# A change to a kernel

A Trainium2 kernel in raw Bass for eight cores. Each change is traced through the code before it is run; then its result is given, and at the end why.

## The inputs

From the reference program:

~~~python
D_MODEL = 1024
BATCH = 4
SEQ = 4096
DEPTH = 1
HEAD_DIM = 64
MIX_WIDTH = D_MODEL
NSA_WIDTH = MIX_WIDTH // 2
DSA_WIDTH = MIX_WIDTH - NSA_WIDTH
NSA_HEADS = NSA_WIDTH // HEAD_DIM
NSA_KV_HEADS = 2
NSA_KV_W = NSA_KV_HEADS * HEAD_DIM
DSA_HEADS = DSA_WIDTH // HEAD_DIM
DSA_KV_HEADS = 2
DSA_KV_W = DSA_KV_HEADS * HEAD_DIM
IDX_HEADS = 4
IDX_DIM = 64
CMP_BLOCK = 32
CMP_STRIDE = 16
CMP_HIDDEN = 256
SEL_BLOCK = 64
SEL_TOPN = 16
WINDOW = 512
DSA_TOPK_MAX = 256
ROPE_THETA = 10000.0
EPS = 1e-6
Q_BLOCK = 128
SEL_Q_BLOCK = 64
NEG = -1e30
FORCE = 1e6
ATTN_SCALE = HEAD_DIM ** -0.5
IN_WIDTHS = (NSA_WIDTH, NSA_KV_W, NSA_KV_W, NSA_KV_W, NSA_KV_W, NSA_KV_W, NSA_KV_W,
             3 * NSA_HEADS, NSA_WIDTH,
             DSA_WIDTH, DSA_KV_W, DSA_KV_W, IDX_HEADS * IDX_DIM, IDX_DIM, IDX_HEADS, DSA_WIDTH)
IN_COLS = sum(IN_WIDTHS)
def setup_inputs(seed: int = 0) -> dict:
    key = jax.random.key(seed)
    k = jax.random.split(key, 18)
    L = DEPTH
    Dh = HEAD_DIM
    def nrm(kk, shape, scale):
        return jax.random.normal(kk, shape, jnp.float32) * scale
    def gain(kk, n):
        return 1.0 + 0.01 * jax.random.normal(kk, (L, n), jnp.float32)
    return {
        "x": nrm(k[0], (BATCH, SEQ, D_MODEL), 1.0),
        "norm_gain": gain(k[1], D_MODEL),
        "w_in": nrm(k[2], (L, D_MODEL, IN_COLS), D_MODEL ** -0.5),
        "nsa_q_gain": gain(k[3], Dh),
        "nsa_kc_gain": gain(k[4], Dh),
        "nsa_ks_gain": gain(k[5], Dh),
        "nsa_kw_gain": gain(k[6], Dh),
        "cmp_pe_k": nrm(k[7], (L, CMP_BLOCK, Dh), 0.1),
        "cmp_k_w1": nrm(k[8], (L, CMP_BLOCK * Dh, CMP_HIDDEN), (CMP_BLOCK * Dh) ** -0.5),
        "cmp_k_b1": nrm(k[9], (L, CMP_HIDDEN), 0.01),
        "cmp_k_w2": nrm(k[10], (L, CMP_HIDDEN, Dh), CMP_HIDDEN ** -0.5),
        "cmp_pe_v": nrm(k[11], (L, CMP_BLOCK, Dh), 0.1),
        "cmp_v_w1": nrm(k[12], (L, CMP_BLOCK * Dh, CMP_HIDDEN), (CMP_BLOCK * Dh) ** -0.5),
        "cmp_v_b1": nrm(k[13], (L, CMP_HIDDEN), 0.01),
        "cmp_v_w2": nrm(k[14], (L, CMP_HIDDEN, Dh), CMP_HIDDEN ** -0.5),
        "dsa_q_gain": gain(k[15], Dh),
        "dsa_k_gain": gain(k[16], Dh),
        "w_out": nrm(k[17], (L, MIX_WIDTH, D_MODEL), MIX_WIDTH ** -0.5),
    }
~~~

## The kernel

This version passes the check below. Parts that the changes do not touch are left out, as marked.

~~~python
import numpy as np
import ml_dtypes
from contextlib import ExitStack
import concourse.bass as bass
import concourse.mybir as mybir
from concourse.bass_utils import run_bass_kernel_spmd
F32 = mybir.dt.float32
BF16 = mybir.dt.bfloat16
U8 = mybir.dt.uint8
ALU = mybir.AluOpType
AF = mybir.ActivationFunctionType
AX = mybir.AxisListType
S_LEN = 4096
NT = 32
# ... lines 15 to 35 left out
    STEPS.extend((kind, i, kt) for kt in kts)
# ... lines 37 to 41 left out
for i_ in range(NQ):
    add_call("dsa", i_, range(2 * i_ + 2))
    add_call("sel", i_, range(2 * i_ + 2))
    if i_ + 1 < NQ:
        add_local(i_ + 1)
MIX_APART = 2
TANH_FROM = 7
FILL = {}
def put(s, *piece):
    FILL.setdefault(s, []).append(piece)
def spread(pieces, lo, hi):
    n = len(pieces)
    for k, piece in enumerate(pieces):
        put(lo + (k * (hi - lo + 1)) // n, *piece)
def front_pieces(j):
# ... lines 57 to 71 stand in the diff
    s0 = d0 + n_
    last_ = max(s0 + n_ - 3, d0 + 1)
    nxt_ = i_ + 1 < NQ
    put(d0 - 1 if i_ == 0 else d0 + max(0, min(7, n_ - 3)), "nsT", i_, 0, 1)
    at_ = d0
# ... lines 77 to 83 stand in the diff
    if nxt_:
        first_ += [("qT", i_ + 1, w, 1) for w in range(2)]
    if i_ + 2 < NQ:
        a_, b_ = front_pieces(i_ + 2)
        if i_ >= MIX_APART:
            b_.insert(4, ("mxT", i_ - 1, 0, 1))
        elif i_ >= 1:
            a_.insert(0, ("mxT", i_ - 1, 0, 1))
        second_ += a_ + b_ + [("qiT", i_ + 2, 0, 1)]
    elif i_ >= 1:
        second_.append(("mxT", i_ - 1, 0, 1))
    if i_ >= 1:
        second_ += [("out", i_ - 1, h, half) for h in range(2) for half in range(2)]
    mid_ = min(last_, at_ + 2)
    if first_:
        spread(first_, at_, mid_)
# ... lines 100 to 104 left out
def job_of(kind, j, w, half):
    return (kind, j, w, half) if kind == "idx" else (kind, j, 0) if kind == "z" else (kind, j, w)
def number_jobs():
# ... lines 108 to 113 left out
    for kind, j, w, half in order:
        key = job_of(kind, j, w, half)
        if key in JOB:
            continue
        JOB[key] = len(JOB)
        if kind in ("idx", "z"):
            BEFORE[key] = [k for k in in_bank if k]
            in_bank = [key, key]
            bank = 1
        else:
            bank = 1 - bank
            BANK[key] = bank
            BEFORE[key] = [k for k in (in_bank[bank],) if k]
            in_bank[bank] = key
number_jobs()
PAIR = {}
READ = {}
n_ = 0
for key_ in JOB:
    if key_[0] == "idx":
# ... lines 134 to 136 left out
    READ[key_] = n_
def build():
    nc = bass.Bass("TRN2", target_bir_lowering=False)
    def din(name, shape, dt=F32):
        return nc.dram_tensor(name, list(shape), dt, kind="ExternalInput").ap()
# ... lines 142 to 148 left out
    gq_d = din("gq", [128, 2, 128])
# ... lines 150 to 164 left out
    with ExitStack() as es:
        def sbuf(stack, name, shape, dt=F32):
            return stack.enter_context(nc.sbuf_tensor("s_" + name, list(shape), dt))
        def psum(name, shape, dt=F32):
            return es.enter_context(nc.psum_tensor("p_" + name, list(shape), dt))
        def sem(name):
            return es.enter_context(nc.semaphore(name))
        i4 = sbuf(es, "i4", [128, 512], BF16)
        ident = i4[:, 0:128]
        mab = sbuf(es, "mab", [128, 256], BF16)
        winneg = sbuf(es, "winneg", [128, 2, 128], BF16)
        gq = sbuf(es, "gq", [128, 2, 128])
        KT = sbuf(es, "KT", [128, 4, S_LEN], BF16)
        Vaug = sbuf(es, "Vaug", [128, NT, 3, 2, 65], BF16)
        KcT = sbuf(es, "KcT", [128, 256], BF16)
# ... lines 180 to 186 stand in the diff
        PB = [PP[0][:, 0, :], PP[0][:, 1, :], PP[1][:, 0, :], PP[1][:, 1, :], OO[:, 0, :], OO[:, 1, :]]
        FT = [FF[:, k, :].bitcast(BF16).rearrange("p (a b) -> p a b", b=128) for k in range(2)]
        T0, T1 = FT
        KcP = OO[:, 1, :].bitcast(BF16)[:, 768:1024].rearrange("p (a b) -> p a b", b=128)
        st_b = sbuf(es, "st1b", [128, 4])
        G = [sbuf(es, "G%d" % k, [128, 24]) for k in range(3)]
        wi = [sbuf(es, "wi%d" % k, [128, 4]) for k in range(2)]
        with ExitStack() as es1:
            xt_a = [sbuf(es1, "xta%d" % k, [128, 1024]) for k in range(3)]
            xn_a = [sbuf(es1, "xna%d" % k, [128, 1024], BF16) for k in range(2)]
            hT_a = [sbuf(es1, "hTa%d" % k, [128, 8, 128], BF16) for k in range(2)]
            kbuf = [sbuf(es1, "kbufa%d" % k, [128, 8, 64]) for k in range(2)]
            ktmp_a = sbuf(es1, "ktmpa", [128, 8, 64])
            ktmp2_a = sbuf(es1, "ktmp2a", [128, 8, 64])
            krot = [sbuf(es1, "krota%d" % k, [128, 8, 64], BF16) for k in range(2)]
            cs_a = [sbuf(es1, "csa%d" % k, [128, 128]) for k in range(2)]
            gk = sbuf(es1, "gk", [128, 6, 64])
            st_a = [sbuf(es1, "st1a%d" % k, [128, 4]) for k in range(2)]
            kst = [sbuf(es1, "ksta%d" % k, [128, 8]) for k in range(2)]
# ... lines 206 to 212 stand in the diff
            cbias = sbuf(es1, "cbias", [128, 4])
            b1s = sbuf(es1, "b1s", [128, 4])
            w2f = sbuf(es1, "w2f", [128, 2, 2, 64])
            w2b = sbuf(es1, "w2b", [128, 2, 2, 64], BF16)
            pef = sbuf(es1, "pef", [128, 2, 32])
            peb = sbuf(es1, "peb", [128, 2, 32], BF16)
            ovl = sbuf(es1, "ovl", [128, 2, 64], BF16)
# ... lines 220 to 226 stand in the diff
        xt = sbuf(es, "xt", [128, 1024])
        kq = [sbuf(es, "kq%d" % w, [128, 8, 64]) for w in range(2)]
        kqi = sbuf(es, "kqi", [128, 4, 64])
        QnT = [sbuf(es, "QnT%d" % k, [128, 4, 128], BF16) for k in range(2)]
        QdT = [sbuf(es, "QdT%d" % k, [128, 4, 128], BF16) for k in range(2)]
        xh = sbuf(es, "xhb", [128, 2048], BF16)
        xn_b = xh[:, 0:1024]
        hT_b = xh[:, 1024:2048].rearrange("p (a b) -> p a b", b=128)
        zt = xh[:].bitcast(F32)
        ktmp_b = sbuf(es, "ktmpb", [128, 8, 64])
        ktmp2_b = sbuf(es, "ktmp2b", [128, 8, 64])
        gcs = sbuf(es, "gcs", [128, 2, 128])
        qr = [sbuf(es, "qr%d" % w, [128, 4, 2, 64], BF16) for w in range(2)]
        qirot = sbuf(es, "qirot", [128, 4, 64], BF16)
        QiT = sbuf(es, "QiT", [128, 2, 128], BF16)
        cs_b = sbuf(es, "csb", [128, 128])
        qrs = sbuf(es, "qrs", [128, 2, 8])
        mhalf = sbuf(es, "mhalf", [128, 8])
        Zs = [sbuf(es, "Zs0", [128, 1024], BF16)]
        with ExitStack() as es3:
            kc = sbuf(es3, "kc", [128, 2, 2, 64])
            kct = sbuf(es3, "kct", [128, 2, 2, 64])
# ... lines 249 to 294 left out
        d_cs2 = sem("d_cs2")
# ... lines 296 to 347 left out
        p_F = sem("p_F")
        a_F = sem("a_F")
        v_cA = sem("v_cA")
        g_xn = sem("g_xn")
        g_qi = sem("g_qi")
        g_qr = sem("g_qr")
        v_cB = sem("v_cB")
        g_ord = sem("g_ord")
        g_A = sem("g_A")
        v_R = sem("v_R")
# ... lines 358 to 363 stand in the diff
        def stage_rows(dst, src, ncols, rows, gain=False):
            nch = (ncols + 599) // 600
            cw = (ncols + nch - 1) // nch
            for r in rows:
                for c in range(nch):
                    c0, c1 = c * cw, min((c + 1) * cw, ncols)
                    staged.append((dst(r, c0, c1), src(r, c0, c1), c1 - c0, r if gain else None))
        def w1_dst(kv):
            return lambda r, c0, c1: w1[kv][:, r * 4:(r + 1) * 4, :].rearrange("p a b -> p (a b)")[:, c0:c1]
        def w1_src(kv):
            return lambda r, c0, c1: w1_d[kv, :, r * 4:(r + 1) * 4, :].rearrange("p a b -> p (a b)")[:, c0:c1]
        stage_rows(lambda r, c0, c1: wKb[:, r, c0:c1], lambda r, c0, c1: wK_d[:, r, c0:c1], 1088, (6, 7), True)
# ... lines 376 to 384 stand in the diff
            if n < N_WK:
                e.wait_ge(v_cast, n + 1)
            elif n < N_LOOP:
                e.wait_ge(g_cast, n + 1 - N_WK)
            else:
                e.wait_ge(v_cast, N_WK + n + 1 - N_LOOP)
        def projections_done(e):
            e.wait_ge(p_mR, NT)
            e.wait_ge(v_kr, NT)
            e.wait_ge(a_kstd, NT)
            e.wait_ge(g_k2, NT)
        def compressed_done(e):
            e.wait_ge(p_cmpo, 2)
            e.wait_ge(p_kT, NT)
# ... lines 399 to 401 left out
            e.wait_ge(v_KT, NT)
            e.wait_ge(v_cb, 2)
            cast_done(e, N_ALL - 1)
            e.wait_ge(g_vc, 2)
            e.wait_ge(g_c1, 2)
        block = es.enter_context(nc.Block())
        @block.sync
        def _(e):
            def stage_in(n):
                dst, src, w, _ = staged[n]
                if n >= 3:
                    cast_done(e, n - 3)
# ... lines 414 to 435 left out
            for dst, src in ((gk[:], gk_d[:, 0:384].rearrange("p (a b) -> p a b", b=64)), (mab[:], mab_d[:, :]),
                             (winneg[:], win_d[:, :, :]), (gq[:], gq_d[:, :, :])):
# ... lines 438 to 444 left out
            for t in range(NT):
                if t + 4 < NT:
# ... lines 447 to 449 left out
                if t >= 1 and t + 1 < NT:
                    load_cs(t + 1)
                if t == 0:
                    stage_in(N_WK)
                stage_in(N_WK + 2 * t + 1)
            def load_x2(j):
                if j >= 1:
                    e.wait_ge(g_xn, j)
                    e.wait_ge(d_x2, 16 * j)
                if j > TANH_FROM:
# ... lines 460 to 466 stand in the diff
            def load_masks(i):
                if i >= 1:
                    e.wait_ge(p_sc, END["cmp", i - 1])
                    e.wait_ge(d_cmpneg, 16 * i)
                e.dma_start(out=cmpneg[:], in_=cmpneg_d[i * 128:(i + 1) * 128, :]).then_inc(d_cmpneg, 16)
                if i >= 1:
                    e.wait_ge(v_nsel, 2 * (i - 1) + 2)
                    e.wait_ge(d_tab, 16 * i)
                e.dma_start(out=tab[:], in_=tab_d[i * 128:(i + 1) * 128, :]).then_inc(d_tab, 16)
            def load_residual(i):
                if i >= 1:
                    e.wait_ge(d_y, 16 * i)
                e.dma_start(out=xr[:], in_=x_own[i * 128:(i + 1) * 128, :]).then_inc(d_res, 16)
            def store(i):
                e.wait_ge(v_out, 2 * i + 2)
                e.dma_start(out=y[i * 128:(i + 1) * 128, :], in_=xr[:]).then_inc(d_y, 16)
            e.wait_ge(a_xn1, NT)
            e.wait_ge(a_sq, NT)
            load_x2(0)
            for n in range(N_LOOP, N_LOOP + 3):
                stage_in(n)
            projections_done(e)
# ... lines 489 to 500 stand in the diff
            load_residual(0)
            load_x2(2)
            load_cs2(2)
            for i in range(NQ):
                if i >= 2:
                    store(i - 2)
                    load_residual(i - 1)
                if i < NQ - 1:
                    load_masks(i + 1)
                if i + 3 < NQ:
                    load_x2(i + 3)
                if i + 3 < NQ:
                    load_cs2(i + 3)
# ... lines 514 to 518 left out
        def _(e):
# ... lines 520 to 530 left out
            def project(t):
# ... lines 532 to 536 left out
                for c in range(8):
                    m = mm(PB[bA][:, 0:448], hT_a[k][:, c, :], wKb[:, c, 0:448], c == 0, c == 7)
# ... lines 539 to 541 left out
                for c in range(8):
                    m = mm(PB[bC][:, 0:384], hT_a[k][:, c, :], wKb[:, c, 704:1088], c == 0, c == 7)
# ... lines 544 to 546 left out
                for kv in range(2):
                    for c in range(8):
                        m = mm(PB[bR][:, kv * 128:(kv + 1) * 128], wKb[:, c, 448 + kv * 128:576 + kv * 128], hT_a[k][:, c, :],
# ... lines 550 to 560 left out
            cast_done(e, N_WK - 1)
            e.wait_ge(v_wK, 4)
            e.wait_ge(g_wK, 2)
            for t in range(NT):
                if t + 1 < NT:
                    x_transpose(t + 1)
                project(t)
                if t >= 2:
                    key_transpose(t - 2)
            def position_bias(kv):
                if kv == 0:
                    cast_done(e, N_WK + 15)
# ... lines 573 to 579 stand in the diff
                    for l in range(32):
                        m = mm(OO[:, 0, n:n + 1], w1[kv][0:64, l, hh * 128:(hh + 1) * 128], peb[0:64, kv, l:l + 1], l == 0, l == 31)
                m.then_inc(p_bias, 1)
            def hidden(kv, hh):
                if kv == 0:
                    e.wait_ge(a_kbuf, NT)
                    e.wait_ge(a_V, NT)
                    e.wait_ge(a_raw, NT)
                else:
                    e.wait_ge(a_hid, hh + 1)
                for l in range(32):
# ... lines 591 to 595 left out
            def compress_out(kv):
                e.wait_ge(a_hid, 2 * kv + 2)
                e.wait_ge(v_cb, kv + 1)
                if kv == 0:
                    e.wait_ge(a_raw, NT)
# ... lines 601 to 613 left out
            def bank_free(key):
                for before in BEFORE[key]:
                    if before[0] == "out":
                        e.wait_ge(v_out, 2 * before[1] + before[2] + 1)
                    else:
                        e.wait_ge(a_F, READ[before])
            def transpose_job(key, srcs):
                bank_free(key)
                for c, src in enumerate(srcs):
                    m = tr(FT[BANK[key]][:, c, :], src)
                m.then_inc(p_F, 1)
            def project_job(key, half, lhs, rhs, c0, n, parts):
                bank = BANK[key]
                if half == 0 or parts == 1:
                    bank_free(key)
                k0, k1 = (0, 8) if parts == 1 else (4 * half, 4 * half + 4)
# ... lines 630 to 633 left out
            def silu_job(j, w, half):
                if (w, half) == (0, 0):
                    bank_free(("z", j, 0))
                for kc in range(4 * half, 4 * half + 4):
                    m = mm(FF[:, w, :], hT_b[:, kc, :], wQb[:, kc, 1024 * w + 512:1024 * w + 1024], kc == 0, kc == 7)
                if (w, half) == (1, 1):
                    m.then_inc(p_F, 1)
            def index_job(key):
                _, j, ch, pair = key
                w = min(512, nkeys(j) - ch * 512)
                bank_free(key)
                e.wait_ge(a_F, READ["qiT", j, 0])
                for h in range(2):
                    rows = slice(64 * h, 64 * h + 64)
                    m = mm(FF[:, h, 0:w], QiT[rows, pair, :], KT[rows, 3, ch * 512:ch * 512 + w], True, True)
                m.then_inc(p_F, 1)
            def piece(kind, j, w, half):
                if kind == "xT":
                    e.wait_ge(g_xn, j + 1)
                    transpose_job((kind, j, w), [xn_b[:, c * 128:(c + 1) * 128] for c in range(8)])
                elif kind == "qi":
# ... lines 655 to 660 stand in the diff
                elif kind == "qiT":
                    e.wait_ge(g_qi, j)
                    transpose_job((kind, j, w), [qirot[:].rearrange("p h d -> p (h d)")[:, c * 128:(c + 1) * 128] for c in range(2)])
                elif kind == "nsT":
                    e.wait_ge(v_nsel, 2 * j + 2)
                    transpose_job((kind, j, w), [nsel[:].rearrange("p g b -> p (g b)")])
                elif kind == "qT":
                    e.wait_ge(g_qr, 2 * j + w + 1)
                    transpose_job((kind, j, w), [qr[w][:, r, :, :].rearrange("p g d -> p (g d)") for r in range(4)])
                elif kind == "mxT":
                    e.wait_ge(g_mix, j + 1)
                    transpose_job((kind, j, w), [mixed[:, c * 128:(c + 1) * 128] for c in range(8)])
                elif kind == "out":
                    e.wait_ge(a_F, READ["mxT", j, 0])
                    project_job((kind, j, w), half, mixT, wOb, 512 * w, 512, 2)
                else:
                    index_job((kind, j, w, half))
            def qk(s):
# ... lines 679 to 682 left out
                if kind == "cmp":
                    e.wait_ge(d_cmpneg, 16 * (i + 1))
                    e.wait_ge(a_F, READ["qT", i, 0])
                    keys, Q = KcT[:, ks], QnT[i % 2]
                    masks = [[(cmpneg[:, ks], i4[:])]] * 2
                elif kind == "win":
# ... lines 689 to 693 left out
                elif kind == "dsa":
                    e.wait_ge(v_negd, i + 1)
                    e.wait_ge(a_F, READ["qT", i, 1])
                    keys, Q = KT[:, 2, ks], QdT[i % 2]
                    masks = [[(negd[:, ks], i4[:])]] * 2
                else:
                    e.wait_ge(d_e4, 16)
                    e.wait_ge(a_F, READ["nsT", i, 0])
# ... lines 702 to 734 left out
            for kind, j, w, half in OPENING:
                if kind == "bias":
                    position_bias(j)
                elif kind == "hid":
                    hidden(j, w)
                elif kind == "key":
                    key_transpose(j)
                elif kind == "cmpo":
                    compress_out(j)
                elif kind == "kct":
                    compressed_key_transpose()
# ... lines 746 to 752 stand in the diff
            e.wait_ge(d_const, N_CONST)
            qk(0)
            qk(1)
            for s in range(len(STEPS)):
                if s + 2 < len(STEPS):
                    qk(s + 2)
                pv(s)
                for p in FILL.get(s, ()):
                    piece(*p)
            for p in EPILOGUE:
                piece(*p)
        @block.scalar
        def _(e):
            def act(out, in_, func, **kw):
                return e.activation(out=out, in_=in_, func=func, **kw)
            def rms(t):
# ... lines 769 to 774 left out
                act(st_a[k][:, 1:2], st_a[k][:, 0:1], AF.Sqrt, scale=1.0 / 1024.0, bias=epsb[:, 0:1]).then_inc(a_rms, 1)
# ... lines 776 to 792 left out
            def key_std(t):
                k = t % 2
                e.wait_ge(v_kss, t + 1)
                act(kst2[k][:, 0:6], kst[k][:, 0:6], AF.Sqrt, scale=1.0 / 64.0, bias=epsb[:, 0:1]).then_inc(a_kstd, 1)
# ... lines 797 to 811 left out
            cast_done(e, N_WK - 1)
            e.wait_ge(v_wK, 4)
            e.wait_ge(g_wK, 2)
            for t in range(NT):
                if t + 1 < NT:
                    copy_hT(t + 1)
                read_keys(t)
                if t + 2 < NT:
# ... lines 820 to 823 left out
                if t + 3 < NT:
                    rms(t + 3)
            def read_hidden(kv, hh):
# ... lines 827 to 830 left out
                act(hidT[:, hh, :, 0:255], PP[hh][:, :, 0:255], AF.Silu, bias=cbias[:, kv * 2 + hh:kv * 2 + hh + 1]).then_inc(a_hid, 1)
# ... lines 832 to 837 left out
            def compressed_key_std():
                e.wait_ge(v_kcs, 1)
                act(kcst[:, 1, :], kcst[:, 0, :], AF.Ln, scale=1.0 / 64.0, bias=epsb[:, 0:1]).then_inc(a_kcs, 1)
# ... lines 841 to 845 left out
            def x_front(j):
                e.wait_ge(d_x2, 16 * (j + 1))
                if j >= 1:
                    e.wait_ge(p_F, JOB["xT", j - 1, 0] + 1)
# ... lines 850 to 852 left out
            def read_out_job(key):
                kind, j, w = key[0:3]
                e.wait_ge(p_F, JOB[key] + 1)
                if kind == "idx":
                    m, n = PAIR[key[1:]], min(512, nkeys(j) - w * 512)
# ... lines 858 to 860 left out
                    act(RR[m % 2][:, :, 0:n], FF[:, :, 0:n], AF.Relu).then_inc(a_F, 1)
                    return
                if kind == "z" and j >= TANH_FROM:
                    act(zt.rearrange("p (a b) -> p a b", b=512), FF[:], AF.Tanh, scale=0.5)
                    e.wait_ge(g_xn, j + 1)
                    act(xt[:].rearrange("p (a b) -> p a b", b=512), FF[:], AF.Copy, scale=0.5).then_inc(a_F, 1)
                    return
                if kind == "z":
                    if j >= 3:
                        e.wait_ge(g_mix, j - 2)
                    act(Zs[j % 3][:].rearrange("p (a b) -> p a b", b=512), FF[:], AF.Silu).then_inc(a_F, 1)
                    return
                T, B = FT[BANK[key]], FF[:, BANK[key], :]
                if kind == "xT":
                    act(hT_b, T, AF.Copy).then_inc(a_F, 1)
                elif kind == "qi":
                    if j >= 2:
                        e.wait_ge(g_qi, j - 1)
# ... lines 879 to 883 left out
                    act(wi[j % 2][:], B[:, 280:284], AF.Copy).then_inc(a_F, 1)
                elif kind == "q":
                    if j >= 1:
                        e.wait_ge(g_qr, 2 * (j - 1) + w + 1)
                    act(kq[w][:].rearrange("p a b -> p (a b)"), B, AF.Copy).then_inc(a_F, 1)
                elif kind == "qiT":
                    act(QiT[:], T[:, 0:2, :], AF.Copy).then_inc(a_F, 1)
                elif kind == "nsT":
                    if j >= 1:
                        e.wait_ge(p_sc, END["sel", j - 1])
                    act(nselT[:], T[:, 0:1, :].to_broadcast([128, 4, 128]), AF.Copy).then_inc(a_F, 1)
                elif kind == "qT":
                    if j >= 2:
                        e.wait_ge(p_sc, END["dsa" if w else "sel", j - 2])
                    act(QT[w][j % 2][:], T[:, 0:4, :], AF.Copy).then_inc(a_F, 1)
                elif kind == "mxT":
                    act(mixT[:], T, AF.Copy).then_inc(a_F, 1)
            def read_out_pieces(pieces):
                for kind, j, w, half in pieces:
                    if kind == "idx":
                        read_out_job((kind, j, w, half))
                    elif kind == "z":
                        if (w, half) == (1, 1):
                            read_out_job((kind, j, 0))
                    elif kind != "out" and half == 1:
                        read_out_job((kind, j, w))
            def evict(kind, i):
                e.wait_ge(p_pv, END[kind, i])
                if i >= 1:
                    if kind in ("cmp", "win"):
                        e.wait_ge(g_A, i)
                    elif i >= 2 or kind == "sel":
                        e.wait_ge(g_mix, i - (kind == "dsa"))
                act(OA[kind][i % len(OA[kind])][:], OO[:, :, 0:4 * WIDTH[kind]], AF.Copy).then_inc(a_ev, 1)
            e.wait_ge(p_xT1, NT)
            x_front(0)
            for kind, j, w, half in OPENING:
                if kind == "hid":
                    if (j, w) == (0, 0):
                        projections_done(e)
                        e.wait_ge(v_hid, 1)
                    read_hidden(j, w)
                elif kind == "cmpo":
                    e.wait_ge(p_kT, NT)
                    read_compressed(j)
                elif kind == "kcs":
                    compressed_key_std()
                elif kind == "kct":
# ... lines 932 to 938 stand in the diff
                e.wait_ge(p_sc, s + 1)
                if s >= 2:
                    e.wait_ge(p_pv, s - 1)
                act(ET[s % 2][:], PP[s % 2][:], AF.Exp, scale=0.125).then_inc(a_exp, 1)
                if s == FIRST[kind, i] and s >= 1:
                    evict(*STEPS[s - 1][0:2])
                read_out_pieces(FILL.get(s - 1, ()))
                if kind == "dsa" and s == FIRST[kind, i] + 1 and i + 2 < NQ:
                    x_front(i + 2)
            evict(*STEPS[-1][0:2])
# ... lines 949 to 951 left out
        def _(e):
            done = Count()
            def tt(out, in0, in1, op):
                return e.tensor_tensor(out=out, in0=in0, in1=in1, op=op)
# ... lines 956 to 963 left out
            def cast(n):
                dst, src, w, row = staged[n]
                e.wait_ge(d_wst[n % 3], 16 * (n // 3 + 1))
                if row is None:
                    e.tensor_copy(out=dst, in_=wst[n % 3][:, 0:w]).then_inc(v_cast, 1)
                else:
                    ts(dst, wst[n % 3][:, 0:w], ngain[:, row:row + 1], None, ALU.mult).then_inc(v_cast, 1)
# ... lines 971 to 981 left out
            def key_norm(t):
# ... lines 983 to 988 left out
                tt(kb[:, 0:6, :], kb[:, 0:6, :], kst[k][:, 0:6].unsqueeze(2).to_broadcast([128, 6, 64]), ALU.mult).then_inc(v_ord, done.tick())
# ... lines 990 to 993 left out
                tt(ktmp_a[:], kb[:], cs_a[k][:, 0:64].unsqueeze(1).to_broadcast([128, 8, 64]), ALU.mult).then_inc(v_ord, done.tick())
# ... lines 995 to 1004 left out
            for r0, stg, d_stg in ((0, stgA, d_stgA), (3, stgB, d_stgB)):
                e.wait_ge(d_stg, 16)
                for r in (0, 2):
                    ts(wKb[:, r0 + r, :], stg[:, r * 1088:(r + 1) * 1088], ngain[:, r0 + r:r0 + r + 1], None, ALU.mult).then_inc(v_wK, 1)
# ... lines 1009 to 1011 left out
            for n in range(N_WK):
                cast(n)
            rms(2)
            e.wait_ge(d_const, N_CONST)
            for t in range(NT):
# ... lines 1017 to 1020 left out
                if t + 3 < NT:
# ... lines 1022 to 1027 left out
            def compressed_keys():
                e.wait_ge(a_cmpo, 1)
                flat = kc[:].rearrange("p c g d -> p (c g) d")
                flat_t = kct[:].rearrange("p c g d -> p (c g) d")
# ... lines 1032 to 1035 left out
                tt(flat, flat, kcst[:, 2, :].unsqueeze(2).to_broadcast([128, 4, 64]), ALU.mult).then_inc(v_ord, done.tick())
                e.wait_ge(v_ord, done.n)
                tt(flat, flat, gkc[:].unsqueeze(1).to_broadcast([128, 4, 64]), ALU.mult).then_inc(v_ord, done.tick())
                e.wait_ge(v_ord, done.n)
                e.wait_ge(d_csc, 16)
                def cs(c0, c1):
                    return cs_c[:, :, c0:c1].unsqueeze(2).to_broadcast([128, 2, 2, c1 - c0])
                tt(kct[:], kc[:], cs(0, 64), ALU.mult)
                tt(kct2[:, :, :, 0:32], kc[:, :, :, 32:64], cs(64, 96), ALU.mult)
                tt(kct2[:, :, :, 32:64], kc[:, :, :, 0:32], cs(96, 128), ALU.mult).then_inc(v_ord, done.tick())
                e.wait_ge(v_ord, done.n)
                tt(kcr[:], kct[:], kct2[:], ALU.add).then_inc(v_kcr, 1)
            copy_KT(NT - 3)
            e.wait_ge(g_k2, NT)
            e.wait_ge(a_kstd, NT)
            e.memset(hidT[:, :, :, 255:256], 0.0).then_inc(v_hid, 1)
            e.wait_ge(d_c1, 80)
            copy_KT(NT - 2)
# ... lines 1054 to 1063 stand in the diff
                ts(g[:], g[:], 1.0, None, ALU.add).then_inc(v_ord, done.tick())
                e.wait_ge(v_ord, done.n)
                e.reciprocal(out=g[:], in_=g[:]).then_inc(v_G, 1)
            def gate_z(j):
                e.wait_ge(a_F, READ["z", j, 0])
                e.wait_ge(g_mix, j - 2)
                stt(Zs[j % 3][:], zt, 1.0, xt[:], ALU.add, ALU.mult).then_inc(v_z, 1)
            def index_scores(j):
                n = nkeys(j)
                for ch in range(nchunks(j)):
                    w = min(512, n - ch * 512)
                    scs = SC[:, ch * 512:ch * 512 + w]
                    for h in range(4):
                        m = PAIR[j, ch, h // 2]
                        rr = RR[m % 2][:, h % 2, 0:w]
                        e.wait_ge(a_F, READ["idx", j, ch, h // 2])
# ... lines 1080 to 1131 left out
            def select(i):
# ... lines 1133 to 1145 left out
                tt(impn, oc, sm[:, 8:16].unsqueeze(2).to_broadcast([128, 8, 64]), ALU.mult).then_inc(v_ord, done.tick())
# ... lines 1147 to 1150 left out
                tt(imp[:], imp[:], tab[:].unsqueeze(1).to_broadcast([128, 2, 64]), ALU.add).then_inc(v_ord, done.tick())
# ... lines 1152 to 1166 left out
            def local_factors(i):
                Gv = G[i % 3][:].rearrange("p (h b) -> p h b", b=3)
                e.wait_ge(a_ev, CALL["win", i] + 1)
                e.wait_ge(v_G, i + 1)
                if i >= 1:
                    e.wait_ge(g_A, i)
                tt(cfA[:, 0:8], sm[:, 8:16], Gv[:, :, 0], ALU.mult)
                e.reciprocal(out=cfA[:, 8:16], in_=OH["win"][0][:, :, 64]).then_inc(v_ord, done.tick())
                e.wait_ge(v_ord, done.n)
                tt(cfA[:, 8:16], cfA[:, 8:16], Gv[:, :, 2], ALU.mult).then_inc(v_cA, 1)
# ... lines 1177 to 1187 left out
                for nh in range(2):
                    e.wait_ge(p_F, JOB["out", i, nh] + 1)
                    xs = xr[:, nh * 512:(nh + 1) * 512]
                    tt(xs, FF[:, BANK["out", i, nh], :], xs, ALU.add).then_inc(v_out, 1)
            gates(0)
            gates(1)
            compressed_done(e)
            e.tensor_copy(out=negd[:, 0:256], in_=mab[:]).then_inc(v_negd, 1)
            for i in range(NQ):
                if i >= 2:
                    residual(i - 2)
# ... lines 1199 to 1207 stand in the diff
                        if i + 2 < NQ and it == 5:
                            gates(i + 2)
                        if TANH_FROM <= i + 2 < NQ and it == 8:
                            gate_z(i + 2)
                    mask_keys(i + 1)
            residual(NQ - 2)
            global_factors(NQ - 1)
            residual(NQ - 1)
        @block.gpsimd
        def _(e):
            e.memset(epsb[:], EPS).then_inc(g_init, 1)
            e.memset(Vaug[:, :, :, :, 64:65], 1.0).then_inc(g_init, 1)
            e.wait_ge(d_gain, 32)
            for r0, stg, d_stg in ((0, stgA, d_stgA), (3, stgB, d_stgB)):
                e.wait_ge(d_stg, 16)
                e.tensor_scalar(out=wKb[:, r0 + 1, :], in0=stg[:, 1088:2176], scalar1=ngain[:, r0 + 1:r0 + 2], scalar2=None,
# ... lines 1224 to 1229 left out
            def cast(n):
                dst, src, w, row = staged[n]
                e.wait_ge(d_wst[n % 3], 16 * (n // 3 + 1))
                if row is None:
                    e.tensor_copy(out=dst, in_=wst[n % 3][:, 0:w]).then_inc(g_cast, 1)
                else:
                    e.tensor_scalar(out=dst, in0=wst[n % 3][:, 0:w], scalar1=ngain[:, row:row + 1], scalar2=None,
                                    op0=ALU.mult).then_inc(g_cast, 1)
            def swap_halves(kb, ktmp2, cs, n):
                sA = cs[:, 64:96].unsqueeze(1).to_broadcast([128, n, 32])
                sB = cs[:, 96:128].unsqueeze(1).to_broadcast([128, n, 32])
# ... lines 1241 to 1243 left out
            for t in range(NT):
# ... lines 1245 to 1249 left out
                cast(N_WK + 2 * t)
                cast(N_WK + 2 * t + 1)
            projections_done(e)
            done = Count()
            def ordered(instruction):
                instruction.then_inc(g_ord, done.tick())
                e.wait_ge(g_ord, done.n)
            def tt(out, in0, in1, op):
                return e.tensor_tensor(out=out, in0=in0, in1=in1, op=op)
            def x_norm(j):
                e.wait_ge(a_x2, j + 1)
                e.wait_ge(d_x2, 16 * (j + 1))
                ordered(e.tensor_scalar(out=st_b[:, 1:2], in0=st_b[:, 0:1], scalar1=1.0 / 1024.0, scalar2=EPS, op0=ALU.mult, op1=ALU.add))
                ordered(tt(st_b[:, 2:3], st_b[:, 1:2], mhalf[:, 0:1], ALU.pow))
                e.tensor_scalar(out=xn_b, in0=xt[:], scalar1=st_b[:, 2:3], scalar2=None, op0=ALU.mult).then_inc(g_xn, 1)
# ... lines 1265 to 1271 stand in the diff
                    e.wait_ge(p_F, JOB["qiT", j - 1, 0] + 1)
                tt(qirot[:], ktmp_b[:, 0:4, :], ktmp2_b[:, 0:4, :], ALU.add).then_inc(g_qi, 1)
            def query_gains(j):
# ... lines 1275 to 1288 stand in the diff
                    ordered(tt(ktmp_b[:, :, 0:n], ktmp_b[:, :, 0:n], ktmp_b[:, :, n:2 * n], ALU.add))
                    n //= 2
                ordered(e.tensor_scalar(out=qrs[:, w, :], in0=ktmp_b[:, :, 0], scalar1=1.0 / 64.0, scalar2=EPS, op0=ALU.mult, op1=ALU.add))
                tt(qrs[:, w, :], qrs[:, w, :], mhalf[:], ALU.pow)
                swap_halves(kb, ktmp2_b, gcs[:, w, :], 8)
                ordered(tt(ktmp_b[:], kb[:], gcs[:, w, 0:64].unsqueeze(1).to_broadcast([128, 8, 64]), ALU.mult))
                ordered(tt(ktmp_b[:], ktmp_b[:], ktmp2_b[:], ALU.add))
                if j >= 1:
                    e.wait_ge(p_F, JOB["qT", j - 1, w] + 1)
                tt(qr[w][:].rearrange("p r g d -> p g r d"), ktmp_b[:].rearrange("p (g r) d -> p g r d", g=2),
                   qrs[:, w, :].rearrange("p (g r) -> p g r", g=2).unsqueeze(3).to_broadcast([128, 2, 4, 64]), ALU.mult).then_inc(g_qr, 1)
            def by(c):
                return c.unsqueeze(2).to_broadcast([128, 8, 64])
            def mix_local(i):
# ... lines 1303 to 1306 left out
                ordered(tt(OH["win"][0][:, :, 0:64], OH["win"][0][:, :, 0:64], by(cfA[:, 8:16]), ALU.mult))
                tt(cA[:], cA[:], OH["win"][0][:, :, 0:64], ALU.add).then_inc(g_A, 1)
            def mix_global(i):
# ... lines 1310 to 1312 left out
                e.wait_ge(a_F, READ["z", i, 0])
                if i >= TANH_FROM:
                    e.wait_ge(v_z, i + 1 - TANH_FROM)
                e.wait_ge(g_A, i + 1)
                if i >= 1:
                    e.wait_ge(p_F, JOB["mxT", i - 1, 0] + 1)
                tt(Os, Os, by(cfB[:, 0:8]), ALU.mult)
                ordered(tt(Od, Od, by(cfB[:, 8:16]), ALU.mult))
                tt(Os, Os, cA[:], ALU.add)
                ordered(tt(mixed[:, 512:1024].rearrange("p (h d) -> p h d", d=64), Od, z[:, 512:1024].rearrange("p (h d) -> p h d", d=64), ALU.mult))
                tt(mixed[:, 0:512].rearrange("p (h d) -> p h d", d=64), Os, z[:, 0:512].rearrange("p (h d) -> p h d", d=64),
                   ALU.mult).then_inc(g_mix, 1)
            ordered(e.memset(mhalf[:], -0.5))
# ... lines 1326 to 1342 stand in the diff
                    if i + 2 < NQ:
                        x_norm(i + 2)
                    e.wait_ge(v_S, 2 * (i + 1))
                if i >= 1:
                    mix_global(i - 1)
                mix_local(i)
                if i + 2 < NQ:
                    if not apart:
                        x_norm(i + 2)
                    index_query(i + 2)
                    query_gains(i + 2)
                    q_norm(i + 2, 0)
                    q_norm(i + 2, 1)
            mix_global(NQ - 1)
    return nc
def _consts(p):
# ... lines 1359 to 1388 left out
    half = 32
    inv_freq = (np.float32(10000.0) ** (-np.arange(half, dtype=np.float32) / np.float32(half))).astype(np.float32)
# ... lines 1391 to 1399 left out
def _prep_weights(inp):
# ... lines 1401 to 1416 left out
    gq = np.stack([np.asarray(inp[n], f)[0] for n in ("nsa_q_gain", "dsa_q_gain")])
    gq = np.concatenate([gq, gq[:, 32:64], gq[:, 0:32]], axis=1)
    d["gq"] = np.ascontiguousarray(np.broadcast_to(gq[None], (128, 2, 128)))
# ... lines 1420 to 1456 left out
~~~

## The check

Each version is built for the chip and then run in the instruction-level simulator with its race detector on. The run must end, and the outputs must be finite and agree with the reference within bounds. A version can fail by a data race, a semaphore race, a deadlock, NaN or inf, wrong values, a read of memory that it has not written, or a refusal by the build. The simulator fills memory that was never written with NaN and refuses most reads of bytes that still belong to an earlier tile.

## Change 1, to the kernel above

~~~diff
--- before.py
+++ after.py
@@ -57,15 +57,17 @@
     return [("xT", j, 0, 1), ("qi", j, 0, 1)], [(k, j, w, half) for k in "qz" for w in range(2) for half in range(2)]
 FRONT = [front_pieces(0), front_pieces(1)]
 QUERIES = [[p for p in b if p[0] == "q"] for _, b in FRONT]
-OPENING = [("key", NT - 2, 0, 0), ("bias", 0, 0, 0), ("key", NT - 1, 0, 0), ("hid", 0, 0, 0)]
-OPENING += FRONT[0][0] + QUERIES[0] + [("hid", 0, 1, 0), ("cmpo", 0, 0, 0)] + [p for p in FRONT[0][1] if p[0] == "z"]
-OPENING += [("bias", 1, 0, 0), ("kcs", 0, 0, 0)]
-OPENING += [("hid", 1, 0, 0), ("kct", 0, 0, 0)] + FRONT[1][0] + [("hid", 1, 1, 0), ("cmpo", 1, 0, 0)]
-OPENING += [("qT", 0, w, 1) for w in range(2)] + QUERIES[1] + [("qiT", 1, 0, 1)]
+OPENING = [("key", NT - 2, 0, 0), ("bias", 0, 0, 0), ("key", NT - 1, 0, 0), ("hid", 0, 0, 0), ("xT", 0, 0, 1)]
+OPENING += [("hid", 0, 1, 0)] + QUERIES[0][0:2] + [("cmpo", 0, 0, 0)] + QUERIES[0][2:4]
+OPENING += [p for p in FRONT[0][1] if p[0] == "z"] + [("kcs", 0, 0, 0), ("qi", 0, 0, 1), ("xT", 1, 0, 1)]
+OPENING += [("bias", 1, 0, 0), ("qi", 1, 0, 1), ("hid", 1, 0, 0), ("hid", 1, 1, 0), ("kct", 0, 0, 0), ("qT", 0, 0, 1)]
+OPENING += [("cmpo", 1, 0, 0), ("qiT", 1, 0, 1)]
 PROLOGUE = [p for p in OPENING if p[0] not in ("bias", "hid", "key", "cmpo", "kcs", "kct")]
+for piece_ in [("idx", 1, 0, 0), ("idx", 1, 0, 1)] + QUERIES[1] + [("qT", 0, 1, 1)]:
+    put(0, *piece_)
 for w_ in range(2):
     for half_ in range(2):
-        put(w_, "z", 1, w_, half_)
+        put(w_ + 1, "z", 1, w_, half_)
 EPILOGUE = [("mxT", NQ - 1, 0, 1)] + [("out", NQ - 1, h, half) for h in range(2) for half in range(2)]
 for i_ in range(NQ):
     d0, n_ = FIRST["dsa", i_], 2 * i_ + 2
@@ -77,7 +79,8 @@
     if nxt_:
         for k_ in range(2 * nchunks(i_ + 1)):
             at_ = min(d0 + k_, last_)
-            put(at_, "idx", i_ + 1, k_ // 2, k_ % 2)
+            if i_ >= 1:
+                put(at_, "idx", i_ + 1, k_ // 2, k_ % 2)
     at_ = min(max(at_, s0 - 4), last_)
     end_ = END["win", i_ + 1] - 2 if nxt_ else END["sel", i_] - 2
     first_, second_ = [], []
@@ -180,7 +183,9 @@
         VcA = sbuf(es, "VcA", [128, 2, 2, 128], BF16)
         epsb = sbuf(es, "epsb", [128, 1])
         wQb = sbuf(es, "wQb", [128, 8, 2332], BF16)
-        wOb = sbuf(es, "wOb", [128, 8, 1024], BF16)
+        wKO = sbuf(es, "wKO", [128, 8704], BF16)
+        wKb = wKO[:].rearrange("p (a b) -> p a b", b=1088)
+        wOb = wKO[:, 0:8192].rearrange("p (a b) -> p a b", b=1024)
         PP = [psum("pp%d" % k, [128, 2, 512]) for k in range(2)]
         OO = psum("oo", [128, 2, 512])
         FF = psum("ff", [128, 2, 512])
@@ -206,7 +211,7 @@
             kst2 = [sbuf(es1, "kst2a%d" % k, [128, 8]) for k in range(2)]
             rawT = sbuf(es1, "rawT", [128, 2, S_LEN], BF16)
             w1k = sbuf(es1, "w1b", [128, 32, 256], BF16)
-            wKb = sbuf(es1, "wKb", [128, 8, 1088], BF16)
+            w1v = sbuf(es1, "w1vb", [128, 32, 256], BF16)
             wst = [sbuf(es1, "wst%d" % k, [128, 600]) for k in range(3)]
             ngain = sbuf(es1, "ngain", [128, 8])
             gkc = sbuf(es1, "gkc", [128, 64])
@@ -220,7 +225,6 @@
             kcr = sbuf(es1, "kcr", [128, 2, 2, 64], BF16)
             cs_c = sbuf(es1, "csc", [128, 2, 128])
             kcst = sbuf(es1, "kcst", [128, 3, 4])
-        w1v = wKb[:].rearrange("p a b -> p (a b)")[:, 0:8192].rearrange("p (l j) -> p l j", j=256)
         w1 = [w1k, w1v]
         stgA = w1k[:].rearrange("p a b -> p (a b)").bitcast(F32)
         stgB = rawT[:].rearrange("p a b -> p (a b)").bitcast(F32)
@@ -358,6 +362,7 @@
         v_S = sem("v_S")
         g_half = sem("g_half")
         g_mix = sem("g_mix")
+        g_gcs = sem("g_gcs")
         v_z = sem("v_z")
         N_CONST = 4 * 16
         staged = []
@@ -376,9 +381,9 @@
         N_WK = len(staged)
         stage_rows(w1_dst(0), w1_src(0), 1024, range(8))
         stage_rows(lambda r, c0, c1: wQb[:, r, c0:c1], lambda r, c0, c1: wQ_d[:, r, c0:c1], 2332, range(8), True)
+        stage_rows(w1_dst(1), w1_src(1), 1024, range(8))
+        N_LOOP = len(staged)
         stage_rows(lambda r, c0, c1: wOb[:, r, c0:c1], lambda r, c0, c1: wO_d[:, r, c0:c1], 1024, range(8))
-        N_LOOP = len(staged)
-        stage_rows(w1_dst(1), w1_src(1), 1024, range(8))
         N_ALL = len(staged)
         assert N_LOOP - N_WK == 2 * NT
         def cast_done(e, n):
@@ -460,7 +465,10 @@
                     e.wait_ge(v_z, j - TANH_FROM)
                 e.dma_start(out=xt[:], in_=x_own[j * 128:(j + 1) * 128, :]).then_inc(d_x2, 16)
             def load_cs2(j):
-                if j >= 1:
+                if j == 1:
+                    e.wait_ge(g_gcs, 1)
+                    e.wait_ge(d_cs2, 16)
+                elif j >= 2:
                     e.wait_ge(g_qr, 2 * j)
                     e.wait_ge(d_cs2, 16 * j)
                 e.dma_start(out=cs_b[:], in_=cs_own_d[j * 128:(j + 1) * 128, :]).then_inc(d_cs2, 16)
@@ -489,12 +497,12 @@
             load_cs2(0)
             e.wait_ge(p_kT, NT)
             e.dma_start(out=cs_c[:], in_=cs_cmp_d.rearrange("(c p) d -> p c d", p=128)).then_inc(d_csc, 16)
+            load_x2(1)
             for n in range(N_LOOP + 3, N_LOOP + 6):
                 stage_in(n)
-            load_x2(1)
+            load_cs2(1)
             for n in range(N_LOOP + 6, N_ALL):
                 stage_in(n)
-            load_cs2(1)
             compressed_done(e)
             load_masks(0)
             e.dma_start(out=e4[:], in_=e4_d[:, :, :]).then_inc(d_e4, 16)
@@ -573,7 +581,7 @@
                     e.wait_ge(g_c1, 2)
                     e.wait_ge(a_V, NT)
                 else:
-                    cast_done(e, N_ALL - 1)
+                    cast_done(e, N_LOOP - 1)
                     e.wait_ge(a_cmpo, 1)
                 for hh in range(2):
                     n = 2 * kv + hh
@@ -655,6 +663,7 @@
                     e.wait_ge(a_F, READ["xT", j, 0])
                     project_job((kind, j, w), 0, hT_b, wQb, 2048, 284, 1)
                 elif kind == "q":
+                    e.wait_ge(a_F, READ["xT", j, 0])
                     project_job((kind, j, w), half, hT_b, wQb, 1024 * w, 512, 2)
                 elif kind == "z":
                     silu_job(j, w, half)
@@ -746,7 +755,7 @@
                 elif kind != "kcs":
                     if (kind, j) == ("xT", 0):
                         e.wait_ge(a_hT1, NT)
-                    elif (kind, j) == ("qi", 0):
+                    elif (kind, j, w, half) == ("q", 0, 0, 0):
                         e.wait_ge(v_KT, NT)
                     piece(kind, j, w, half)
             compressed_done(e)
@@ -932,7 +941,7 @@
                     read_compressed_keys()
                 elif kind not in ("bias", "key"):
                     read_out_pieces([(kind, j, w, half)])
-                    if (kind, j, w, half) == ("q", 0, 1, 1):
+                    if (kind, j) == ("xT", 0):
                         x_front(1)
             compressed_done(e)
             for s, (kind, i, kt) in enumerate(STEPS):
@@ -1054,10 +1063,14 @@
             compression_bias(0)
             copy_KT(NT - 1)
             e.wait_ge(p_mR, NT)
-            for n in range(N_LOOP, N_ALL):
+            for n in range(N_LOOP, N_LOOP + 8):
                 cast(n)
             compressed_keys()
+            for n in range(N_LOOP + 8, N_LOOP + 11):
+                cast(n)
             compression_bias(1)
+            for n in range(N_LOOP + 11, N_ALL):
+                cast(n)
             def gates(j):
                 g = G[j % 3]
                 e.wait_ge(a_F, READ["qi", j, 0])
@@ -1199,9 +1212,12 @@
                 if i >= 1:
                     global_factors(i - 1)
                 select(i)
-                local_factors(i)
+                if i >= 1:
+                    local_factors(i)
                 if i + 1 < NQ:
                     index_scores(i + 1)
+                    if i == 0:
+                        local_factors(i)
                     bracket(i + 1)
                     for it in range(NIT):
                         search_pass(i + 1, it)
@@ -1265,7 +1281,7 @@
             def index_query(j):
                 e.wait_ge(a_F, READ["qi", j, 0])
                 e.wait_ge(d_cs2, 16 * (j + 1))
-                e.wait_ge(g_qr, 2 * j)
+                e.wait_ge(g_qr, 2 * j if j >= 2 else 1)
                 swap_halves(kqi, ktmp2_b, cs_b, 4)
                 ordered(tt(ktmp_b[:, 0:4, :], kqi[:], cs_b[:, 0:64].unsqueeze(1).to_broadcast([128, 4, 64]), ALU.mult))
                 if j >= 2:
@@ -1275,14 +1291,15 @@
                 e.wait_ge(d_cs2, 16 * (j + 1))
                 if j >= 1:
                     e.wait_ge(g_qr, 2 * j)
-                ordered(tt(gcs[:], gq[:], cs_b[:].unsqueeze(1).to_broadcast([128, 2, 128]), ALU.mult))
+                tt(gcs[:], gq[:], cs_b[:].unsqueeze(1).to_broadcast([128, 2, 128]), ALU.mult).then_inc(g_gcs, 1)
+                e.wait_ge(g_gcs, j + 1)
             def q_norm(j, w):
                 kb = kq[w]
                 e.wait_ge(a_F, READ["q", j, w])
                 if j >= 1 or w == 1:
                     e.wait_ge(g_qr, 2 * j + w)
-                if j >= 1:
-                    e.wait_ge(g_qi, j)
+                if j >= 1 or w == 1:
+                    e.wait_ge(g_qi, max(j, 1))
                 ordered(tt(ktmp_b[:], kb[:], kb[:], ALU.mult))
                 n = 32
                 while n >= 1:
@@ -1326,17 +1343,17 @@
             e.wait_ge(d_const, N_CONST)
             x_norm(0)
             query_gains(0)
+            x_norm(1)
             q_norm(0, 0)
-            x_norm(1)
+            index_query(1)
             q_norm(0, 1)
-            index_query(1)
             query_gains(1)
-            q_norm(1, 0)
-            q_norm(1, 1)
             compressed_done(e)
             for k in range(NIT + 2):
                 m = e.memset(halves[:, k:k + 1], 0.5 ** k)
             m.then_inc(g_half, 1)
+            q_norm(1, 0)
+            q_norm(1, 1)
             for i in range(NQ):
                 apart = i >= MIX_APART and i + 1 < NQ
                 if apart:
~~~

### Trace

1. The hunks in order.
- OPENING is reordered: xT0, hid01, q0, cmpo0, z0, kcs, qi0, xT1, bias1, qi1, hid10, hid11, kct, qT(0,0), cmpo1, qiT1. FILL[0] receives idx(1,0,0/1), the q1 halves and qT(0,1); z1 moves to FILL[1] and FILL[2]. This touches FF banks, p_F and a_F.
- The loop no longer puts idx for i=0.
- `wKO` holds both `wKb` and `wOb`; `w1v` gets its own 16384 bytes.
- New semaphore `g_gcs`; w1v staging goes before N_LOOP and wOb after it.
- load_cs2(1) waits on `g_gcs`; load_x2(1) and load_cs2(1) move earlier.
- PE: bias(1) waits for cast N_LOOP-1; q waits for xT; the v_KT wait moves to q(0,0,0).
- ACT: x_front(1) follows xT0.
- DVE: wOb casts are split around compressed_keys and compression_bias(1); local_factors(0) moves behind index_scores(1).
- Pool: the waits and order of index_query, query_gains and q_norm change; q_norm(1,*) goes behind compressed_done.

2. Space and legality. `wKO` is 8704*2 = 17408 bytes and replaces 16384 in `es`; in `es1`, 17408 becomes 16384. The sum with `es1` open does not change; later it grows by 1024. The total cannot be formed from the printed lines. The views divide exactly: 8704 = 8*1088 and 8192 = 8*1024. No operand has an illegal form.

3. Does a wOb cast overwrite wKb while projections still read it? DVE has `e.wait_ge(p_mR, NT)` directly before the first wOb cast. project issues the A, C and R groups in that order, and R feeds p_mR. The tensor engine page of the Trainium skill states that matmuls start and complete in program order, so p_mR = 32 covers every wKb read. Closed.

4. Staging counts. w1 gives 8*2 = 16, wQ 8*4 = 32, w1v 16: 64 = 2*NT, so the assertion holds. Pool casts w1v in its loop. bias(1) waits for `cast_done(e, N_LOOP - 1)`, the last w1v cast, before reading `w1[1]`; hidden(1) follows on PE. wOb is cast by DVE, n = N_LOOP..N_LOOP+15 over three ranges 8+3+5 = 16. compressed_done waits for N_ALL-1, hence v_cast N_WK+16, before any "out" piece. Closed.

5. Can SP and DVE block each other? SP stages three wOb pieces, passes projections_done, load_cs2(0), p_kT 32, then load_x2(1) on g_xn 1. x_norm(0) needs a_x2 1, from x_front(0) ahead of ACT's opening. load_cs2(1) needs g_gcs 1, from query_gains(0), which follows x_norm(0) and needs only d_cs2 16. So DVE's casts up to +7 get their data. compressed_keys then needs a_cmpo 1, and cmpo0 needs no wOb piece. compression_bias(1) needs bias(1), which needs a_cmpo 1 and Pool casts. No cycle.

6. Is cs_b overwritten too soon? Its only reader for block 0 is query_gains(0), whose read increments g_gcs; no index_query(0) exists. Block 1 is read by index_query(1) and query_gains(1); load_cs2(2) waits for g_qr 4, which follows both through g_qi and g_gcs 2. Only query_gains increments g_gcs, so `e.wait_ge(g_gcs, j + 1)` is met by that call.

7. Pool scratch. Order: x_norm0, gains0, x_norm1, q_norm(0,0), index_query1, q_norm(0,1), gains1. index_query(1) rewrites ktmp_b after g_qr 1, the last read by q_norm(0,0). q_norm(0,1) waits for g_qi 1, the end of index_query(1). gains1 rewrites gcs after g_qr 2. q_norm(1,0) waits for g_qr 2 and g_qi 1, q_norm(1,1) for g_qr 3. Each reuse has a wait, so the warning about separate Q7 cores is met.

8. hT_b and xn_b. q0, z0 and qi0 all stand before xT1 on PE, so ACT's copy of xT1 comes after those reads. q1 and z1 run in FILL[0..2], before xT2. x_front(1) waits for p_F of xT0, so x_norm(1) cannot write xn_b under the transpose. q now waits for `READ["xT", j, 0]` itself; z0 follows q0. Sound.

9. FF bank at the start. Formerly qi0 was the second prologue job and waited for v_KT 32; now q(0,0) is second and carries that wait. xT0 keeps a_hT1. BANK and BEFORE come from PROLOGUE, rebuilt from OPENING.

10. FILL[0] by hand. PE issues qk0, qk1, qk2, pv0, then idx(1,0,0), which needs qiT1 read (last in OPENING). ACT at s=1 does exp(1), perhaps an evict, then reads FILL[0] in the same order. The q1 read needs g_qr 1 and 2, available before Pool's compressed_done. qT(0,1) needs g_qr 2. The dsa steps for block 0 need qT(0,1) read before their qk, issued two steps ahead, so FIRST["dsa",0] must be at least 3. The cmp and win counts are in lines left out; a two-tile window after one cmp step would give exactly 3. nsT goes to d0-1, behind z1 there, and needs select(0), which DVE performs before index_scores(1).

11. DVE trip 0: select(0), index_scores(1), local_factors(0). The first needs the cmp eviction, the second FILL[0] reads, the third the win eviction, which ACT reaches later. Increasing order, no cycle. sm is read by local_factors before bracket. In trip 1 the old order returns.

12. Pool's q_norm(1,*) stands behind compressed_done. That wait needs p_cmpo 2 and casts, none from q_norm(1). SP stops at load_cs2(2) on g_qr 4 only after the masks and e4 for block 0 are issued. q_norm(1,w) rewrites qr[w] after p_F of qT(0,w), both issued by FILL[0].

13. PSUM in OO. KcP is bank 1. Formerly ACT read kct before hid11, so cmpo1's `a_hid` 4 also implied that the kct read was over. Now hid11 stands ahead of kct on ACT, and a_hid 4 no longer implies it. Does cmpo1 write bank 1 under ACT's KcP read? The PSUM page of the Trainium skill makes that a collision even on disjoint columns. The output address of compress_out and its further waits, like those of the key transpose, are in lines left out; nothing printed establishes a shared bank or its absence. It stays an open risk, not a finding.

14. Weighing. No printed line gives a cycle, an unwritten read or a wrong index. The riskiest new overlay, wOb on wKb, is closed by `e.wait_ge(p_mR, NT)`. The residual doubts are the kct/cmpo1 order in OO, the first dsa step index, and 1024 bytes of space. A pass is expected; a data race on the OO bank would be the likeliest failure.

Verdict before the run: it passes the check (chance of passing: 63 in 100).

### Result

The version passed the check.

## Why change 1 passed

A near version failed with a data race:

~~~text
RaceCondition: Single-core race (core 0)
READ(s_xhb) without proper synchronization with prior op WRITE(s_xhb) which is Activation instruction #291, but this READ is only synchronized with Activation instructions through #289.
Prior Instruction I-16116 : ACT Activation out=[dt.bfloat16@s_xhb_set+1024:[[2048, 128], [1, 1024]]] in=[dt.bfloat16@p_ff_set:[[2048, 128], [1, 1024]], 0, 1, 0] func=ActivationFunctionType.Copy  update:S[a_F]++1
[cut]
~~~

From that version to this one:

~~~diff
--- before.py
+++ after.py
@@ -664,4 +664,5 @@
                     project_job((kind, j, w), 0, hT_b, wQb, 2048, 284, 1)
                 elif kind == "q":
+                    e.wait_ge(a_F, READ["xT", j, 0])
                     project_job((kind, j, w), half, hT_b, wQb, 1024 * w, 512, 2)
                 elif kind == "z":
~~~

The change moves the block-0 query projections ahead of `("qi", 0, 0, 1)`: OPENING now runs `xT` 0, hid(0,1), then `QUERIES[0][0:2]`. In the kernel before the change `qi` stood directly after `xT`, and its `e.wait_ge(a_F, READ["xT", j, 0])` covered the `q` pieces behind it on the same queue. With `q` first, nothing else covers hT_b. `bank_free` does not help q(0,0): `bank = 1 - bank` puts it in the other FF bank from `xT` 0, so it waits on no read of `xT` 0. The second projection, q(0,1), would be covered by its shared bank.

The added wait in the `q` branch closes this. The near version lacks only that line, and its message shows the gap: the prior op is an ACT `Copy` from `p_ff` into `s_xhb` at 1024, which is `hT_b = xh[:, 1024:2048]`, and it increments a_F. The READ is synchronized only through ACT #289, not #291. The message is cut before it names the reader. The one added line stands in the `q` branch, and q(0,0) is the only `q` piece without other cover: the `q` pieces of later blocks follow their own `qi`, which waits itself, and z0 follows q0.

The rule is from the code and the message: PE's read of hT_b must wait for ACT's copy into it, here by the a_F count. The effect on a chip was not run.

The trace in hindsight. The forecast was right. One slip is in step 1, which lists q0 whole before cmpo0: `QUERIES[0][2:4]`, that is q(0,1), stands behind cmpo0, and nothing rests on that. Step 8 decided it: "q now waits for `READ["xT", j, 0]` itself; z0 follows q0". It did not say that q(0,0) alone lacked cover, and step 14 did not mention this wait; it named the wOb overlay as the riskiest. The counts recompute: 16+32+16 = 64 staged pieces, the v_cast target N_WK+16, and 17408 and 16384 bytes.

Steps 10 and 13 rested on left-out lines: the first dsa step index and the bank of `compress_out`. The run shows that the build fits, that the run ends, and that the detector found no race there. It shows no chip behaviour.

To carry over. When queue pieces are reordered, check each piece that relied on an earlier neighbour's semaphore wait. Here a `q` piece moved ahead of `qi` needs its own wait for the copy into hT_b, because the alternate PSUM bank gives it none.
